# A change to a kernel

A Trainium2 kernel in raw Bass. Each change is traced through the code before it is run; then its result is given, and at the end why.

## The inputs

From the reference program:

~~~python
D_MODEL = 1024
BATCH = 1
SEQ = 1024
DEPTH = 1
CHUNK = 64
Q_BLOCK = 128
D_PLE = 256
D_MIX = D_MODEL
RET_WIDTH = D_MIX // 2
RET_HEADS = 4
RET_HEAD_DIM = RET_WIDTH // RET_HEADS
MLA_HEADS = 4
MLA_NOPE_DIM = 128
MLA_ROPE_DIM = 64
MLA_V_DIM = (D_MIX - RET_WIDTH) // MLA_HEADS
MLA_QK_DIM = MLA_NOPE_DIM + MLA_ROPE_DIM
Q_LORA = 256
KV_LORA = 128
D_FF = -(-8 * D_MODEL // (3 * 256)) * 256
ROPE_BASE = 10000.0
RMS_EPS = 1e-6
GN_EPS = 1e-5
IN_SIZES = (RET_WIDTH, RET_WIDTH, RET_WIDTH, RET_WIDTH, Q_LORA, KV_LORA, MLA_ROPE_DIM)
IN_COLS = sum(IN_SIZES)
IN_SPLITS = tuple(int(v) for v in np.cumsum(IN_SIZES)[:-1])
kernel_name = "hybrid_retention_mla_block"
_drawn_inputs = setup_inputs
def setup_inputs(seed: int = 0) -> dict:
    key = jax.random.key(seed)
    ks = jax.random.split(key, 20)
    f32 = jnp.float32
    def w(k, shape, fan_in):
        return jax.random.normal(k, shape, f32) * (fan_in ** -0.5)
    def gain(k, shape):
        return 1.0 + 0.02 * jax.random.normal(k, shape, f32)
    start = jax.random.randint(ks[2], (BATCH, 1), 0, 4096, dtype=jnp.int32)
    positions = (start + jnp.arange(SEQ, dtype=jnp.int32)[None, :]).astype(jnp.int32)
    return {
        "x": jax.random.normal(ks[0], (BATCH, SEQ, D_MODEL), f32),
        "p": jax.random.normal(ks[1], (DEPTH, BATCH, SEQ, D_PLE), f32),
        "positions": positions,
        "mix_norm_g": gain(ks[3], (DEPTH, D_MODEL)),
        "w_in": w(ks[4], (DEPTH, D_MODEL, IN_COLS), D_MODEL),
        "q_norm_g": gain(ks[5], (DEPTH, Q_LORA)),
        "w_uq": w(ks[6], (DEPTH, Q_LORA, MLA_HEADS * MLA_QK_DIM), Q_LORA),
        "kv_norm_g": gain(ks[7], (DEPTH, KV_LORA)),
        "w_ukv": w(ks[8], (DEPTH, KV_LORA, MLA_HEADS * (MLA_NOPE_DIM + MLA_V_DIM)), KV_LORA),
        "w_o": w(ks[9], (DEPTH, D_MIX, D_MODEL), D_MIX),
        "ffn_norm_g": gain(ks[10], (DEPTH, D_MODEL)),
        "w_ffn_gate": w(ks[11], (DEPTH, D_MODEL, D_FF), D_MODEL),
        "w_ffn_up": w(ks[12], (DEPTH, D_MODEL, D_FF), D_MODEL),
        "w_ffn_down": w(ks[13], (DEPTH, D_FF, D_MODEL), D_FF),
        "ple_norm_g": gain(ks[14], (DEPTH, D_MODEL)),
        "w_ple_gate": w(ks[15], (DEPTH, D_MODEL, D_MODEL), D_MODEL),
        "w_ple_proj": w(ks[16], (DEPTH, D_PLE, D_MODEL), D_PLE),
        "final_norm_g": gain(ks[17], (D_MODEL,)),
    }
def setup_inputs(seed=0):
    import zlib
    import numpy as np
    out = dict(_drawn_inputs(seed))
    spreads = {}
    factors = {'mix_norm_g': 3.549,
     'q_norm_g': 8.0,
     'kv_norm_g': 8.0,
     'ffn_norm_g': 4.538,
     'ple_norm_g': 8.0,
     'final_norm_g': 2.872}
    for name, (base, spread) in spreads.items():
        noise = np.random.default_rng([zlib.crc32(name.encode()), seed]).standard_normal(out[name].shape)
        drawn = base * np.exp(spread * noise) if base else spread * noise
        out[name] = __import__('jax').numpy.asarray(drawn.astype(out[name].dtype))
    for name, factor in factors.items():
        out[name] = (out[name] * factor).astype(out[name].dtype)
    return out
~~~

## The kernel

This version passes the check below. Parts that the changes do not touch are left out, as marked.

~~~python
from contextlib import ExitStack
import numpy as np
import concourse.bass as bass
from concourse import mybir
F32 = mybir.dt.float32
F32R = mybir.dt.float32r
I32 = mybir.dt.int32
ALU = mybir.AluOpType
ACT = mybir.ActivationFunctionType
AXX = mybir.AxisListType.X
P = 128
S = 1024
D = 1024
T = S // P
K = D // P
CHUNK = 64
HEADS = 4
HD = 128
ROPE = 64
QL, KVL = 256, 128
MLA_IN = QL + KVL + ROPE
# ... lines 22 to 26 left out
HALF = 512
# ... lines 28 to 35 left out
C_IDENT, C_INV, C_DEC = 0, P, P + 64
# ... lines 37 to 56 left out
def build(nc, t_in, out):
    ctx = ExitStack()
    with ctx:
# ... lines 60 to 63 left out
        X = sb("X", [P, T * D])
        HTH = sb("HTH", [P, K, S], F32R)
        HTL = sb("HTL", [P, K, S], F32R)
        WF = sb("WF", [P, 20480], F32R)
        RAW = sb("RAW", [P, 4096])
        TMP = sb("TMP", [P, 4096])
        TAB = sb("TAB", [P, 2, T, 64])
        CST = sb("CST", [P, C_END])
# ... lines 72 to 76 left out
        PIH = sb("PIH", [P, 1])
        GNE = sb("GNE", [P, 1])
        ST = sb("ST", [P, 128])
        GK = sb("GK", [P, 3 * K])
# ... lines 81 to 88 left out
        QDEC = GB[:, HALF:2 * HALF]
        def tmp(a, n):
            return TMP[:, a:a + n]
        def bank(b, n=HALF):
            return PS[:, b, 0:n]
        class Norm:
            def __init__(self, name, rows=True, turned=True, split=True):
# ... lines 96 to 99 left out
                if turned:
                    self.turned = sem(name + "_turned")
                if split:
                    self.hi = sem(name + "_hi")
                    self.lo = sem(name + "_lo")
        n_mix, n_ple = Norm("mix", rows=False, turned=False), Norm("ple", rows=False)
        n_ffn, n_out = Norm("ffn", split=False), Norm("final", turned=False, split=False)
        s_att = sem("s_att")
        s_e = [sem(f"s_e{i}") for i in range(4)]
        s_ident, s_const, s_gain, s_gk = sem("s_ident"), sem("s_const"), sem("s_gain"), sem("s_gk")
        s_warm, w_even_hi, w_even_lo = sem("s_warm"), sem("w_even_hi"), sem("w_even_lo")
        s_x = [sem(f"s_x{i}") for i in range(4)]
        s_raw = [sem(f"s_raw{i}") for i in range(4)]
        s_rawb = [sem(f"s_rawb{i}") for i in range(4)]
        w_hi, w_lo = sem("w_hi"), sem("w_lo")
        s_setup, s_tab, s_sin = sem("s_setup"), sem("s_tab"), sem("s_sin")
        lat_done, ckv_out = sem("lat_done"), sem("ckv_out")
        lat_rstd, lat_rows, lat_rope = sem("lat_rstd"), sem("lat_rows"), sem("lat_rope")
        def big(slot, part, k, n=HALF):
            a = slot * 8192 + part * 4096 + k * HALF
            return WF[:, a:a + n]
        def raw(m):
            return RAW[:, (m % 4) * 1024:(m % 4) * 1024 + 1024]
        M_LAT, M_RET, M_WO1, M_FFN = 0, 4, 20, 24
        M_PLE = M_FFN + NG * 6
        def arrived(eng, m, more=0):
            eng.wait_ge(s_raw[m % 4], 16 * (m // 4 + 1) + more)
        def split_hi(e, m, dst, src, more=0):
            arrived(e, m, more * 4)
            nc.scalar.copy(dst, src).then_inc(w_hi, 1)
        def split_lo(e, m, dst, hi, src, more=0):
            e.wait_ge(w_hi, m + 1 + more)
            nc.vector.tensor_tensor(dst, src, hi.bitcast(F32), ALU.subtract).then_inc(w_lo, 1)
# ... lines 133 to 138 left out
        def gained_hi(dst, src, gain):
            return nc.scalar.activation(dst, src, ACT.Copy, scale=gain)
        def gained_lo(dst, src, hi, gain):
            return nc.vector.scalar_tensor_tensor(dst, src, gain, hi.bitcast(F32), ALU.mult, ALU.subtract)
        def mixed_hi(gains, g, c, src, n=HALF):
# ... lines 144 to 146 left out
            last.then_inc(w_hi, 1)
        def mixed_lo(gains, g, c, src, n=HALF):
# ... lines 149 to 152 left out
            last.then_inc(w_lo, 1)
        def product(dst, tile, slot, n=HALF):
            tok = slice(tile * P, tile * P + P)
            for k in range(K):
                w_h, w_l = big(slot, 0, k, n), big(slot, 1, k, n)
                nc.tensor.matmul(dst, HTH[:, k, tok], w_h, start=(k == 0), stop=False)
                nc.tensor.matmul(dst, HTH[:, k, tok], w_l, start=False, stop=False)
                last = nc.tensor.matmul(dst, HTL[:, k, tok], w_h, start=False, stop=(k == K - 1))
            return last
        def norm_squares(e, s, t, col, src, junk):
            nc.scalar.activation(junk, src, ACT.Square, accum_out=ST[:, col + t:col + t + 1]).then_inc(s.squares, 1)
        def norm_rstd(e, s, t, col):
            e.wait_ge(s.squares, t + 1)
            c = ST[:, col + t:col + t + 1]
            r = ST[:, col + 8 + t:col + 9 + t]
# ... lines 168 to 170 left out
        def norm_rows(e, s, t, col, src, dst):
            e.wait_ge(s.rstd, 2 * t + 2)
            r = ST[:, col + 8 + t:col + 9 + t]
            nc.vector.scalar_tensor_tensor(dst, src, r, GB[:, :], ALU.mult, ALU.mult).then_inc(s.normed, 1)
        def norm_turn(e, s, t, src):
            if t >= 2:
                e.wait_ge(s.lo, 2 * t - 2)
            b = 2 * (t % 2)
            for k in range(K):
                last = nc.tensor.transpose(PS[:, b + k // 4, (k % 4) * P:(k % 4) * P + P], src[:, k * P:k * P + P], ident)
            last.then_inc(s.turned, 1)
        def rstd_of(col, t):
            return ST[:, col + 8 + t:col + 9 + t]
        def turned_hi(e, s, t):
            e.wait_ge(s.turned, t + 1)
            for j in range(2):
                src = bank(2 * (t % 2) + j).rearrange("p (k n) -> p k n", k=4)
                nc.scalar.copy(HTH[:, 4 * j:4 * j + 4, t * P:t * P + P], src).then_inc(s.hi, 1)
        def turned_lo(e, s, t):
            for j in range(2):
                e.wait_ge(s.hi, 2 * t + j + 1)
                src = bank(2 * (t % 2) + j).rearrange("p (k n) -> p k n", k=4)
                d = slice(t * P, t * P + P)
                nc.vector.tensor_tensor(HTL[:, 4 * j:4 * j + 4, d], src,
                                        HTH[:, 4 * j:4 * j + 4, d].bitcast(F32), ALU.subtract).then_inc(s.lo, 1)
        TURNED_AT = (2048, 3072, 6144, 7168, None, 2048, 3072, None)
        def rows_turned(t):
            a = TURNED_AT[t]
            x = tmp(2048, 1024) if a is None else X[:, a:a + 1024]
            return x.rearrange("p (k n) -> p k n", k=K)
        def sp_1(e):
            w = t_in["w_in"].rearrange("(k p) n -> p k n", p=P)
            def turned(t):
                if t >= 4:
                    e.wait_ge(s_e[t % 4], 16)
                if t >= 5:
                    e.wait_ge(n_mix.lo, 10 if t == 7 else 2 * (t - 5) + 2)
                e.dma_start(rows_turned(t), t_in["x_turned"][t]).then_inc(s_e[t % 4], 16)
            def rows(t):
                if t >= 2:
                    e.wait_ge(n_mix.squares, t - 1)
                e.dma_start(X3[:, t % 2, :], t_in["x"][t * P:(t + 1) * P, :]).then_inc(s_x[t % 4], 16)
            def weights(k):
                a = k % 2 * MLA_IN
                e.dma_start(raw(k // 2)[:, a:a + MLA_IN],
                            w[:, k, 4 * HALF:4 * HALF + MLA_IN]).then_inc((s_rawb if k % 2 else s_raw)[k // 2], 16)
# ... lines 217 to 231 stand in the diff
            e.dma_start(POS[:, :], t_in["positions"]).then_inc(s_const, 16)
            e.dma_start(GC[:, 0:QL], t_in["q_norm_g"].partition_broadcast(P)).then_inc(s_const, 16)
            e.dma_start(GC[:, QL:QL + KVL], t_in["kv_norm_g"].partition_broadcast(P)).then_inc(s_const, 16)
            turned(4)
            rows(2)
            sp_head_weights(e, 0, 0)
            turned(5)
            sp_head_weights(e, 0, 1)
            rows(3)
            turned(6)
# ... lines 242 to 244 left out
            turned(7)
# ... lines 246 to 250 left out
        LAT_AT = (4, 5, 0, 1, 2, 3, 6, 7)
        def pool_setup(e):
            nc.gpsimd.memset(IDLE, 0.0).then_inc(s_setup, 1)
            nc.gpsimd.memset(NEGH[:, :], -0.5).then_inc(s_setup, 1)
            nc.gpsimd.memset(PIH[:, :], float(np.pi / 2)).then_inc(s_setup, 1)
            nc.gpsimd.memset(GNE[:, :], GN_EPS).then_inc(s_setup, 1)
            e.wait_ge(s_setup, 4)
        def pool_1(e):
            pool_setup(e)
            def latent_rstd(t):
                e.wait_ge(ckv_out, 2 * t + 2)
                q, kv = ST[:, 16 + 2 * t:17 + 2 * t], ST[:, 17 + 2 * t:18 + 2 * t]
# ... lines 263 to 265 left out
                c = ST[:, 32 + 2 * t:34 + 2 * t]
                nc.gpsimd.tensor_tensor(c, ST[:, 16 + 2 * t:18 + 2 * t], NEGH[:, 0:2], ALU.pow).then_inc(lat_rstd, 1)
                e.wait_ge(lat_rstd, 4 * t + 3)
                nc.gpsimd.tensor_tensor(c, c, rstd_of(0, t).to_broadcast([P, 2]), ALU.mult).then_inc(lat_rstd, 1)
            for t in range(T):
                norm_rstd(e, n_mix, t, 0)
                latent_rstd(t)
        def act_1(e):
            def squares(t):
                e.wait_ge(s_x[t % 4], 16 * (t // 4 + 1))
                if t:
                    e.wait_ge(n_mix.squares, t)
                norm_squares(e, n_mix, t, 0, X3[:, t % 2, :], tmp(0, 1024))
            def high(t, k=0, n=K):
                if t == 0 and k:
                    e.wait_ge(s_ident, 16)
                else:
# ... lines 283 to 306 stand in the diff
                if t >= 1:
                    latent_squares(e, t - 1)
                squares(t)
                if 3 <= t <= 6:
                    c = t - 3
                    arrived(e, M_RET + c)
                    e.wait_ge(s_rawb[c], 32)
                    mixed_hi(GK, 0, c, raw(c))
# ... lines 315 to 318 left out
        def latent_squares(e, t):
            e.wait_ge(lat_done, t + 1)
            b = PS[:, LAT_AT[t]]
            if t:
                e.wait_ge(ckv_out, 2 * t)
            e.wait_ge(n_mix.rstd, 2 * t + 2)
            r = rstd_of(0, t)
            nc.scalar.activation(SINK_Q, b[:, 0:QL], ACT.Square, scale=r, accum_out=ST[:, 16 + 2 * t:17 + 2 * t]).then_inc(ckv_out, 1)
            nc.scalar.activation(SINK_KV, b[:, QL:QL + KVL], ACT.Square, scale=r,
                                 accum_out=ST[:, 17 + 2 * t:18 + 2 * t]).then_inc(ckv_out, 1)
# ... lines 329 to 351 left out
        def tables_act(e):
            e.wait_ge(s_tab, N_TAB)
            turns = tmp(1536, 512).rearrange("p (t n) -> p t n", t=T)
            nc.scalar.activation(SIN, COS, ACT.Sin).then_inc(s_sin, 1)
            e.wait_ge(s_sin, 1)
            nc.scalar.activation(COS, turns, ACT.Sin, bias=PIH[:, 0:1], scale=-1.0).then_inc(s_sin, 1)
        def dve_1(e):
            def weights_lo(c):
# ... lines 360 to 383 stand in the diff
                if t == 2:
                    e.wait_ge(s_const, 16 * 4)
                if t in (3, 4):
                    tables_dve(e, t == 3)
                if 3 <= t <= 6:
                    weights_lo(t - 3)
                if t >= 2:
                    latent_rows(e, t - 2)
            for t in range(T - 2, T):
                latent_rows(e, t)
        def latents_rope(e):
            e.wait_ge(lat_rows, 3 * T)
            z = CKV[:, :, QL + KVL:MLA_IN].rearrange("p t (h n) -> p t h n", h=2)
# ... lines 397 to 404 left out
            nc.vector.tensor_copy(CKV[:, :, MLA_IN:HALF], CKV[:, :, QL + KVL:MLA_IN]).then_inc(lat_rope, 1)
        def latent_rows(e, t):
            b = PS[:, LAT_AT[t]]
            e.wait_ge(n_mix.rstd, 2 * t + 2)
            e.wait_ge(ckv_out, 2 * t + 2)
            nc.vector.tensor_scalar(CKV[:, t, QL + KVL:MLA_IN], b[:, QL + KVL:MLA_IN], rstd_of(0, t), None,
                                    ALU.mult).then_inc(lat_rows, 1)
            e.wait_ge(lat_rstd, 4 * t + 4)
            for n, (a, b_end) in enumerate(((0, QL), (QL, QL + KVL))):
                nc.vector.scalar_tensor_tensor(CKV[:, t, a:b_end], b[:, a:b_end], ST[:, 32 + 2 * t + n:33 + 2 * t + n],
                                               GC[:, a:b_end], ALU.mult, ALU.mult).then_inc(lat_rows, 1)
        def idle_products(n):
            for _ in range(n):
                nc.tensor.matmul(bank(7, P), IDLE, IDLE, start=True, stop=True)
# ... lines 419 to 439 stand in the diff
        rot_ab, rot = sem("rot_ab"), sem("rot")
        qk_turned, qk_out, qd_out = sem("qk_turned"), sem("qk_out"), sem("qd_out")
        r_scores, r_probs, r_okv = sem("r_scores"), sem("r_probs"), sem("r_okv")
        r_state = sem("r_state")
        def carried(u):
            return u % T < T - 1
        def states_before(u):
# ... lines 447 to 449 left out
        NR = HEADS * T
# ... lines 451 to 461 left out
        def sp_head_weights(e, h, c):
            w = t_in["w_in"][:, 0:4 * HALF].rearrange("(k p) (s c) -> p k s c", p=P, s=4)
            e.wait_ge(w_lo, 4 * h + c + 1)
            for k in range(2):
                e.dma_start(RAW[:, c * 1024 + k * HALF:c * 1024 + (k + 1) * HALF].rearrange("p (s c) -> p s c", s=4),
                            w[:, 2 * c + k, :, h * HD:(h + 1) * HD]).then_inc((s_rawb if k else s_raw)[c], 16)
        def sp_retention(e):
            for h in range(1, HEADS):
                for c in range(4):
                    sp_head_weights(e, h, c)
        def sp_out_weights(e, half, m0, which):
            w = t_in["w_o"].rearrange("(k p) n -> p k n", p=P)
            for c in which:
                e.wait_ge(w_lo, m0 + c - 3)
                for k in range(2):
                    e.dma_start(raw(m0 + c)[:, k * HALF:(k + 1) * HALF],
                                w[:, 2 * c + k, half * HALF:(half + 1) * HALF]).then_inc((s_rawb if k else s_raw)[c], 16)
# ... lines 479 to 487 left out
        def latents_hi(e, t):
# ... lines 489 to 491 left out
            nc.scalar.copy(CT[0][:, :, t * P:t * P + P],
                           bank(7).rearrange("p (k n) -> p k n", k=4)).then_inc(lat_hi, 1)
        def latents_lo(e, t):
            e.wait_ge(lat_hi, t + 1)
            d = slice(t * P, t * P + P)
# ... lines 497 to 500 left out
        def latent_queries(e, t):
# ... lines 502 to 506 left out
            tok = slice(t * P, t * P + P)
            three(bank(QUERY_BANK[t], 256), [([CT[x][:, k, tok] for x in range(2)], [WR[y][:, k] for y in range(2)])
                                             for k in range(2)]).then_inc(b_q, 1)
        def latent_values(e, t):
            free, count = ((z_out, 2 * NR), (qk_out, NR))[t] if t < 2 else (b_v_out, t - 1)
            e.wait_ge(free, count)
            tok = slice(t * P, t * P + P)
            three(bank(VALUE_BANK[t]), [([CT[x][:, 2, tok] for x in range(2)], WV)]).then_inc(b_v, 1)
        def rotary_turn(e, t):
# ... lines 516 to 519 left out
            for h in range(HEADS):
                last = nc.tensor.transpose(PS[:, TURN_BANK[t], h * P:h * P + P], QS[t % 2][:, h * P:h * P + P], ident)
            last.then_inc(b_turn, 1)
        def rotary_products(e, t):
# ... lines 524 to 526 left out
            z = bank(QUERY_BANK[t], 256).rearrange("p (g n) -> p g n", g=2 * HEADS)
            for x, table in ((QA[t % 2], COS), (QB[t % 2], SIN)):
                w = table[:, t, 0:64:2].unsqueeze(1).to_broadcast([P, 2 * HEADS, 32])
                nc.vector.tensor_tensor(x.rearrange("p (g n) -> p g n", g=2 * HEADS), z, w,
                                        ALU.mult).then_inc(b_ab, 1)
        def rotary_sums(e, t):
            a, b, q = (x[t % 2].rearrange("p (h i n) -> p h i n", h=HEADS, i=2) for x in (QA, QB, QRF))
            e.wait_ge(b_ab, 2 * t + 2)
            if t >= 2:
# ... lines 536 to 542 stand in the diff
            elif t == 1:
# ... lines 544 to 551 stand in the diff
            nc.vector.tensor_tensor(qs[:, :, 64:128], QRF[t % 2].rearrange("p (h n) -> p h n", h=HEADS), qs[:, :, 0:64],
                                    ALU.subtract).then_inc(b_qs, 1)
        def value_rows(e, t):
            e.wait_ge(b_v, t + 1)
            nc.scalar.copy(VALL[:, t], bank(VALUE_BANK[t])).then_inc(b_v_out, 1)
        def rotary_rows(e, t):
            e.wait_ge(b_turn, t + 1)
            nc.scalar.copy(QRA[:, :, t * P:t * P + P],
                           bank(TURN_BANK[t]).rearrange("p (h n) -> p h n", h=HEADS)).then_inc(b_qr, 1)
        def pe_2(e):
            e.wait_ge(s_ident, 32)
            for s in range(NR + 3):
                if s < 5:
                    e.wait_ge(lat_rows, 3 * (1, 3, 4, 6, 7)[s])
                if s < NR:
                    if s % T == 0:
                        e.wait_ge(w_lo, M_RET + 4 * (s // T + 1))
# ... lines 569 to 613 left out
        def act_2(e):
            for s in range(NR + 1):
# ... lines 616 to 627 left out
                if 0 <= u < NR:
# ... lines 629 to 632 left out
                    nc.scalar.copy(QKT[u % 2], bank(B_T, 2 * P)).then_inc(qk_out, 1)
                if s < NR - T and s % 2 == 0:
# ... lines 635 to 638 left out
                    e.wait_ge(s_rawb[c], 16 * (head + 3))
# ... lines 640 to 674 left out
        def dve_2(e):
            e.wait_ge(s_sin, 2)
            e.wait_ge(s_const, 16 * 5)
            for s in range(NR + 3):
# ... lines 679 to 709 left out
                if 0 <= u < NR:
                    e.wait_ge(r_okv, u + 1)
                    nc.vector.bn_stats(ST[:, 68:74], bank(B_O[u % 2], P)).then_inc(gn_stats, 1)
# ... lines 713 to 721 left out
                    nc.vector.bn_aggr(ST[:, 64:66], ST[:, 68:74]).then_inc(gn_stats, 1)
# ... lines 723 to 729 left out
                if s < NR - T and s % 2 == 0:
# ... lines 731 to 733 left out
                    e.wait_ge(w_hi, M_RET + 4 + 4 * head + c + 1)
# ... lines 735 to 742 left out
        b_qh, o_w_hi, o_w_lo = sem("b_qh"), sem("o_w_hi"), sem("o_w_lo")
# ... lines 744 to 759 left out
        QA, QB, QRF = ([RAW[:, a:a + 256], RAW[:, a + 256:a + 512]] for a in (2560, 3072, 3584))
        QS = [QDEC, CST[:, C_DEC:C_DEC + HALF]]
# ... lines 762 to 770 left out
        def sp_3(e):
            e.wait_ge(w_lo, M_WO1)
# ... lines 773 to 785 left out
        def all_heads(width, a, n):
            if width == QK:
                return RAWQ.rearrange("p k (h n) -> p k h n", h=HEADS)[:, :, :, a:a + n]
            return RAW[:, 1536:2560].rearrange("p (h n) -> p h n", h=HEADS)[:, :, a:a + n]
        def latent_weights_hi(e, t):
            if t == 2:
                e.wait_ge(s_att, 64)
                for k in range(2):
                    nc.scalar.copy(WR[0][:, k].rearrange("p (h n) -> p h n", h=HEADS),
                                   all_heads(QK, HD, ROPE)[:, k]).then_inc(b_w, 1)
            if t == 4:
                nc.scalar.copy(WV[0].rearrange("p (h n) -> p h n", h=HEADS), all_heads(2 * HD, HD, HD)).then_inc(b_w, 1)
            if t == 6:
                head_w_hi(e, 0)
        def latent_weights_lo(e, t):
            if t == 2:
                for k in range(2):
                    e.wait_ge(b_w, k + 1)
                    nc.vector.tensor_tensor(WR[1][:, k].rearrange("p (h n) -> p h n", h=HEADS),
                                            all_heads(QK, HD, ROPE)[:, k],
                                            WR[0][:, k].rearrange("p (h n) -> p h n", h=HEADS).bitcast(F32),
                                            ALU.subtract).then_inc(b_w_lo, 1)
            if t == 4:
                e.wait_ge(b_w, 3)
                nc.vector.tensor_tensor(WV[1].rearrange("p (h n) -> p h n", h=HEADS), all_heads(2 * HD, HD, HD),
                                        WV[0].rearrange("p (h n) -> p h n", h=HEADS).bitcast(F32),
                                        ALU.subtract).then_inc(b_w_lo, 1)
            if t == 6:
# ... lines 814 to 835 stand in the diff
        def pe_3a(e):
            for t in range(4, T):
                latent_queries(e, t)
                latent_values(e, t)
                rotary_turn(e, t - 3)
            rotary_turn(e, T - 3)
            e.wait_ge(b_qr, 2)
            head_queries(e, 0, 0)
# ... lines 844 to 846 left out
        def head_w_hi(e, h):
            nc.scalar.copy(WQ[0], RAWQ[:, :, bass.ds(h * QK, HD)]).then_inc(a_w, 1)
            nc.scalar.copy(WK[0], RAW[:, bass.ds(h * 2 * HD + 1536, HD)]).then_inc(a_w, 1)
# ... lines 850 to 855 left out
        def head_queries(e, h, b):
            if b == 0:
                e.wait_ge(a_w_lo, h * 2 + 2)
            blk = slice(b * HALF, (b + 1) * HALF)
            three(bank(2 + b), [([WQ[x][:, k] for x in range(2)], [CT[y][:, k, blk] for y in range(2)])
                                for k in range(2)]).then_inc(a_proj, 1)
        def head_keys(e, h, blocks=(0, 1)):
            for b in blocks:
                blk = slice(b * HALF, (b + 1) * HALF)
                three(bank(b), [(WK, [CT[y][:, 2, blk] for y in range(2)])]).then_inc(a_proj, 1)
        PLACES = ((QT, 2), (QT, 3), (KT, 0), (KT, 1))
        def head_hi(e, h, part, amid=None):
            for n in (2 * part, 2 * part + 1):
                where, b = PLACES[n]
                e.wait_ge(a_proj, h * 4 + n + 1)
                blk = slice((b % 2) * HALF, (b % 2 + 1) * HALF)
                nc.scalar.copy(where[0][:, blk], bank(b)).then_inc(a_hi, 1)
                if amid and n == 0:
                    amid()
                if n == 2:
                    nc.scalar.copy(QR[:, 0:2 * P], rotary(h, slice(0, 2 * P))).then_inc(a_qr, 1)
                    if amid:
                        amid()
            if part == 1:
                if amid:
                    e.wait_ge(b_qr, T)
                nc.scalar.copy(QR[:, 2 * P:S], rotary(h, slice(2 * P, S))).then_inc(a_qr, 1)
        def rotary(h, tok):
            return HTH[:, bass.ds(h, 1), tok].rearrange("p a n -> p (a n)")
# ... lines 885 to 896 left out
        def pe_head(e, h, early, after):
            def scores(t):
# ... lines 899 to 904 left out
                tok = slice(t * P, t * P + P)
# ... lines 906 to 942 left out
        def out_weights_hi(e, h, i):
            e.wait_ge(s_att, h * 32 + 96)
            nc.scalar.copy(WF[:, bass.ds(h * 1024 + 8192 + i * HALF, HALF)], RAWO[:, i * HALF:(i + 1) * HALF]).then_inc(o_w_hi, 1)
        def out_weights_lo(e, h):
            e.wait_ge(o_w_hi, h * 2 + 2)
            nc.gpsimd.tensor_tensor(WF[:, bass.ds(h * 1024 + 12288, 1024)], RAWO,
                                    WF[:, bass.ds(h * 1024 + 8192, 1024)].bitcast(F32), ALU.subtract).then_inc(o_w_lo, 1)
        def act_head(e, h, early, late, after, turned=None):
            def exp(t):
# ... lines 952 to 955 left out
                nc.scalar.activation(dst, score_banks(t), ACT.Exp, bias=ST[:, 76 + t % 2:77 + t % 2],
                                     scale=SCALE, accum_out=ST[:, 78 + t % 2:79 + t % 2]).then_inc(a_exp, 1)
# ... lines 958 to 962 left out
            for t in range(T):
# ... lines 964 to 981 left out
                nc.scalar.copy(PT[t % 2][:, 0:n], src).then_inc(a_pt, 1)
            after()
            out_hi(T - 1)
        def dve_head(e, h, early, after, turned=None):
# ... lines 986 to 997 left out
            def out_lo(t):
                e.wait_ge(a_o_hi, h * T + t + 1)
                d = slice(t * P, t * P + P)
                nc.vector.tensor_tensor(HTL[:, bass.ds(h + 4, 1), d], bank(6 + t % 2, P).unsqueeze(1),
                                        HTH[:, bass.ds(h + 4, 1), d].bitcast(F32), ALU.subtract).then_inc(a_o_lo, 1)
            def divide(t):
                e.wait_ge(a_exp, h * T + t + 1)
                n = (t + 1) * P
                nc.vector.reciprocal(ST[:, 80 + t % 2:81 + t % 2], ST[:, 78 + t % 2:79 + t % 2]).then_inc(a_rec, 1)
                e.wait_ge(a_rec, h * T + t + 1)
                p = tmp((t % 2) * 1024, n)
                nc.vector.tensor_scalar(p, p, ST[:, 80 + t % 2:81 + t % 2], None, ALU.mult).then_inc(a_prob, 1)
# ... lines 1010 to 1093 left out
        def dve_retention_lo(e, tiles):
            for t in tiles:
                e.wait_ge(rt_hi, t + 1)
                d = slice(t * P, t * P + P)
                nc.vector.tensor_tensor(HTL[:, 0:4, d], bank((t + 2) % 4).rearrange("p (k n) -> p k n", k=4),
                                        HTH[:, 0:4, d].bitcast(F32), ALU.subtract).then_inc(rt_lo, 1)
# ... lines 1100 to 1156 left out
        def z_part(which, y, k, n=P):
# ... lines 1158 to 1169 left out
        def sp_4(e):
            e.wait_ge(a_w_lo, 2 * HEADS)
            sp_out_weights(e, 1, M_WO1, (0, 1))
            e.wait_ge(a_vh, 2 * HEADS)
            for t in range(4, T):
                e.dma_start(X3[:, t, :], t_in["x"][t * P:(t + 1) * P, :]).then_inc(s_x[t % 4], 16)
            e.wait_ge(o_w_lo, HEADS)
# ... lines 1177 to 1182 left out
            e.wait_ge(w_lo, M_WO1 + 2)
            sp_gate_up(e, 0)
            e.wait_ge(w_lo, M_WO1 + 4)
# ... lines 1186 to 1193 left out
        def out_product(e, n):
# ... lines 1195 to 1197 left out
            if n == 0:
                e.wait_ge(o_w_lo, HEADS)
# ... lines 1200 to 1207 left out
        def pe_4(e):
            for n in range(2, 2 * T):
                if n == T:
                    e.wait_ge(w_lo, M_WO1 + 4)
# ... lines 1212 to 1214 left out
            def first_block(q, which, ks, last_k):
                dst = two(bank(4 + 2 * q + which))
                for k in ks:
                    w_h, w_l = (z_part(which, y, k) for y in range(2))
# ... lines 1219 to 1223 left out
            low, high = range(0, 4), range(4, K)
            e.wait_ge(f_w_lo, 7)
            e.wait_ge(f_b_lo, 2 * 4)
            first_block(0, 0, range(K), K - 1).then_inc(f_prod, 1)
# ... lines 1228 to 1231 left out
            first_block(0, 1, high, K - 1).then_inc(f_prod, 1)
# ... lines 1233 to 1235 left out
            first_block(1, 1, low, K - 1).then_inc(f_prod, 1)
            first_block(1, 0, high, K - 1).then_inc(f_prod, 1)
            first_block(1, 1, high, K - 1).then_inc(f_prod, 3)
# ... lines 1239 to 1244 left out
        def turn_rows(s, i):
# ... lines 1246 to 1249 left out
            last.then_inc(s.turned, 1)
        def ffn_squares(e, i):
# ... lines 1252 to 1255 left out
            nc.scalar.activation(HTH[:, :, t * P:t * P + P], X3[:, t, :].rearrange("p (k n) -> p k n", k=K), ACT.Square,
                                 accum_out=ST[:, 48 + i:49 + i]).then_inc(n_ffn.squares, 1)
# ... lines 1258 to 1262 left out
        def act_4(e):
            def b_hi(i):
                p = i // 2
                e.wait_ge(n_ffn.turned, i + 1)
                e.wait_ge(n_ffn.squares, i + 1)
                if i % 2 == 0:
                    nc.scalar.copy(pair_cols("B11", 0, p), as_k(bank(0))).then_inc(f_b_hi, 1)
                    nc.scalar.copy(pair_cols("B21", 0, p), as_k(bank(1))).then_inc(f_b_hi, 1)
                    return
                if p < 3:
                    e.wait_ge(f_t_lo, 2 * p)
                    nc.scalar.copy(T_RAW3, bank(2)).then_inc(f_r12, 1)
                    nc.scalar.copy(pair_cols("B22", 0, p), as_k(bank(3))).then_inc(f_b_hi, 1)
                    nc.scalar.copy(pair_cols("B12", 0, p), as_k(bank(2))).then_inc(f_b_hi, 1)
                else:
                    nc.scalar.copy(pair_cols("B12", 0, p), as_k(bank(2))).then_inc(f_b_hi, 1)
                    nc.scalar.copy(pair_cols("B22", 0, p), as_k(bank(3))).then_inc(f_b_hi, 1)
                    e.wait_ge(f_t_lo, 2 * p)
                    e.wait_ge(f_b_lo, 4 * p + 3)
                    nc.scalar.copy(T_RAW3, bank(2)).then_inc(f_r12, 1)
            def t_hi(p):
                for n, name in ((2, "T2"), (4, "T3")):
                    e.wait_ge(f_t, 4 * p + n)
                    nc.scalar.copy(pair_cols(name, 0, p), as_k(t_raw(name, p))).then_inc(f_t_hi, 1)
            for c in range(4):
                e.wait_ge(s_rawb[c], 16 * (HEADS + 2))
# ... lines 1289 to 1291 left out
            for which in range(2):
                nc.scalar.copy(z_part(which, 0, 0, 1024), raw_gu(0, 1024 * which, 1024)).then_inc(f_w_hi, 3 + which)
# ... lines 1294 to 1309 left out
            for p in range(4):
                e.wait_ge(f_t, 4 * p + 1)
                e.wait_ge(f_prod, 3)
                nc.scalar.copy(pair_cols("T1", 0, p), as_k(t_raw("T1", p))).then_inc(f_t_hi, 1)
# ... lines 1314 to 1316 left out
            for p in range(4):
                e.wait_ge(f_prod, 7)
                nc.scalar.copy(pair_cols("T4", 0, p), as_k(t_raw("T4", p))).then_inc(f_t_hi, 1)
        def z_silu(e, q):
            e.wait_ge(n_ffn.turned, T)
# ... lines 1322 to 1327 left out
        def dve_4(e):
# ... lines 1329 to 1340 left out
            def t_sums(p):
                e.wait_ge(n_ffn.turned, 2 * p + 2)
# ... lines 1343 to 1439 left out
        def weight_hi(e, j, name):
# ... lines 1441 to 1447 left out
            nc.scalar.copy(part(name, 0), part_raw(j, name)).then_inc(f_w_hi, 1)
# ... lines 1449 to 1510 left out
        def pe_block(e, j):
            def strassen(name, dst, first):
                e.wait_ge(f_w_lo, split_upto(j, name))
                for k in range(4):
                    w_h, w_l = (part(name, y)[:, k * P:k * P + P] for y in range(2))
# ... lines 1516 to 1557 left out
        def first_product(e, j):
# ... lines 1559 to 1563 left out
            nc.scalar.copy(bank(bank_a(j)), bank(bank_x(j))).then_inc(f_dup, 1)
        def act_block(e, j):
# ... lines 1566 to 1577 left out
            nc.scalar.copy(SUM5, y).then_inc(f_p5, 1)
# ... lines 1579 to 1730 left out
        def sp_moving(e, c, which):
            w = t_in["w_ffn_down"]
            for g in which:
# ... lines 1734 to 1743 left out
                if c < CHUNKS:
                    odd, late = g % 2, g // 2
                    rows = w[c * 4 * P:(c + 1) * 4 * P].rearrange("(a b p) n -> b p a n", a=2, b=2)
                    e.dma_start(as_2(raw(g)), rows[odd, :, :, late * HALF:(late + 1) * HALF]).then_inc(s_raw[g], 16)
                elif g < 2:
                    e.wait_ge(s_rows, 48 * (PAIRS - 1) + 64)
                    ops = HID[1:3, PAIRS - 1] if g else HID[0:4:3, PAIRS - 1]
                    e.dma_start(as_2(raw(g)), ops.rearrange("o p n -> p o n")).then_inc(s_raw[g], 16)
                else:
                    r = NB - 2 + g - 2
                    e.dma_start(raw(g), w[r * P:(r + 1) * P, :]).then_inc(s_raw[g], 16)
        def moving_arrived(e, c, g):
            e.wait_ge(s_raw[g], RAW_BASE + 16 * (c + 1))
        def moving_sum(e, c, n):
            if n == 0:
# ... lines 1759 to 1761 left out
                nc.gpsimd.tensor_tensor(raw(0), raw(2), raw(0), ALU.subtract).then_inc(r_t, 1)
            if n == 1:
# ... lines 1764 to 1769 left out
                nc.gpsimd.tensor_tensor(T_BUF, raw(3), raw(0), ALU.subtract).then_inc(r_t, 1)
            if n == 2:
                e.wait_ge(r_t, 4 * c + 1)
                nc.gpsimd.tensor_tensor(raw(2), raw(3), raw(2), ALU.subtract).then_inc(r_t, 1)
            if n == 3:
# ... lines 1775 to 1777 left out
                nc.gpsimd.tensor_tensor(T_BUF, raw(1), T_BUF, ALU.subtract).then_inc(r_t, 1)
        def ring_hi(e, u):
# ... lines 1780 to 1790 left out
            nc.scalar.copy(ring(u, 1, 0), as_2(moving_raw(u))).then_inc(d_hi, 1)
            done, count = rows_arrived(u)
            e.wait_ge(done, count)
            nc.scalar.copy(ring(u, 0, 0), as_2(rows_raw(u))).then_inc(d_hi, 1)
# ... lines 1795 to 1802 left out
        def pe_step(e, s):
# ... lines 1804 to 1807 left out
            for p in range(4):
# ... lines 1809 to 1818 left out
                for k in range(2):
                    h_h, h_l = (ring(s, 0, y)[:, k, p * P:p * P + P] for y in range(2))
                    w_h, w_l = (ring(s, 1, y)[:, k, :] for y in range(2))
# ... lines 1822 to 1838 left out
        def down_hi(e, n):
            moving_arrived(e, CHUNKS, n)
            e.wait_ge(f_down, 4 * (26 if n < 2 else 28) + 4)
            nc.scalar.copy(down_part(n, 0), raw(n)).then_inc(d_hi, 1)
# ... lines 1843 to 1846 left out
        def pe_down(e, more):
            e.wait_ge(d_lo, STEPS + 4)
            for t in range(T):
                for half in range(2):
# ... lines 1851 to 1856 left out
                    for jj in range(GROUP):
                        h_h, h_l = (down_part(jj, y, t * P, P) for y in range(2))
                        w_h, w_l = (down_part(2 + jj, y, half * HALF, HALF) for y in range(2))
# ... lines 1860 to 1922 left out
        def piece_hi(e, z):
            a, _ = piece_at(z)
            e.wait_ge(s_e[z % 4], 16 * (z // 4 + 3))
            if z == 0:
                e.wait_ge(f_prod, 7 * NB)
            if 2 <= z < 6:
                for i in range(2):
                    x = piece_raw(z)[:, i * HALF:(i + 1) * HALF]
                    gained_hi(x, x, piece_gain(z, i)).then_inc(e_scaled, 1)
                e.wait_ge(e_scaled, 2 * z - 2)
            if z < 6:
                nc.scalar.copy(WF[:, a:a + 1024], piece_raw(z)).then_inc(e_hi, 1)
# ... lines 1935 to 1956 left out
        def sp_piece(e, z):
            if z < 2:
                e.wait_ge(e_lo if z else r_alo, 1)
                e.dma_start(piece_raw(z), t_in["w_ple_proj"][z * P:(z + 1) * P, :]).then_inc(s_e[z % 4], 16)
# ... lines 1961 to 1967 left out
            e.dma_start(piece_raw(z).rearrange("p (k n) -> p k n", k=2),
                        w[:, 2 * c:2 * c + 2, half * HALF:(half + 1) * HALF]).then_inc(s_e[z % 4], 16)
        def sp_6(e):
# ... lines 1971 to 1977 left out
            for t in range(T - 1):
                e.wait_ge(n_out.normed, t + 1)
                e.dma_start(out[t * P:(t + 1) * P, :], raw(t)).then_inc(s_out[t % 4], 16)
# ... lines 1981 to 2141 left out
        def pe_6(e):
            for u in range(2 * T):
                half, t = u // T, u % T
                tok = slice(t * P, t * P + P)
# ... lines 2146 to 2152 left out
                for kh in range(2):
                    e.wait_ge(e_lo, 2 + 4 * half + 2 * kh + 2)
                    for k in range(4):
                        a = GATE_AT[half][kh] + HALF * k
                        w_h, w_l = WF[:, a:a + HALF], WF[:, a + 2048:a + 2048 + HALF]
# ... lines 2158 to 2254 left out
~~~

## The check

Each version is built for the chip and then run in the instruction-level simulator with its race detector on. The run must end, and the outputs must be finite and agree with the reference within bounds. A version can fail by a data race, a semaphore race, a deadlock, NaN or inf, wrong values, a read of memory that it has not written, or a refusal by the build. The simulator fills memory that was never written with NaN and refuses most reads of bytes that still belong to an earlier tile.

## Change 1, to the kernel above

~~~diff
--- before.py
+++ after.py
@@ -217,15 +217,15 @@
             def turned_half(k, arrived_half):
                 e.dma_start(rows_turned(0)[:, k:k + 4], t_in["x_turned"][0][:, k:k + 4]).then_inc(arrived_half, 16)
             turned_half(0, s_e[0])
-            for k in range(4):
+            weights(0)
+            turned(1)
+            for k in range(1, 4):
                 weights(k)
             turned_half(4, s_ident)
             for k in range(4, K):
                 weights(k)
-            turned(1)
-            e.wait_ge(s_e[1], 16)
+            turned(2)
             rows(0)
-            turned(2)
             rows(1)
             turned(3)
             e.dma_start(CST[:, C_INV:C_END], t_in["table"][:, C_INV:C_END]).then_inc(s_const, 16)
@@ -283,24 +283,26 @@
                     e.wait_ge(s_e[t % 4], 16 * (t // 4 + 1))
                 d = slice(t * P, t * P + P)
                 nc.scalar.copy(HTH[:, k:k + n, d], rows_turned(t)[:, k:k + n]).then_inc(n_mix.hi, n // 4)
-            def slices(c):
-                for i in range(2):
-                    e.wait_ge((s_rawb if i else s_raw)[c], 16)
-                    a = 8192 + c * 1024 + i * HALF
-                    gained_hi(WF[:, a:a + MLA_IN], raw(c)[:, i * MLA_IN:(i + 1) * MLA_IN],
-                              GK[:, 2 * c + i:2 * c + i + 1]).then_inc(w_hi if i else w_even_hi, 1)
+            def slices(c, i):
+                e.wait_ge((s_rawb if i else s_raw)[c], 16)
+                a = 8192 + c * 1024 + i * HALF
+                gained_hi(WF[:, a:a + MLA_IN], raw(c)[:, i * MLA_IN:(i + 1) * MLA_IN],
+                          GK[:, 2 * c + i:2 * c + i + 1]).then_inc(w_hi if i else w_even_hi, 1)
             e.dma_start(GK[:, :], t_in["gains"]).then_inc(s_gk, 16)
             e.wait_ge(s_setup, 4)
             nc.scalar.activation(ST[:, 120:121], PIH[:, 0:1], ACT.Square).then_inc(s_warm, 1)
             e.wait_ge(s_gk, 16)
             high(0, 0, 4)
-            slices(0)
-            slices(1)
+            slices(0, 0)
+            high(1, 0, 4)
+            slices(0, 1)
+            slices(1, 0)
+            slices(1, 1)
             high(0, 4, 4)
-            slices(2)
-            slices(3)
-            high(1, 0, 4)
             high(1, 4, 4)
+            for c in (2, 3):
+                slices(c, 0)
+                slices(c, 1)
             for t in range(T):
                 if t + 2 < T:
                     high(t + 2)
@@ -360,24 +362,26 @@
                 e.wait_ge(w_hi, M_RET + c + 1)
                 mixed_lo(GK, 0, c, raw(c))
             def low(t, k=0, n=K):
-                e.wait_ge(n_mix.hi, 2 * t + (k + n) // 4)
+                e.wait_ge(n_mix.hi, k // 2 + t + 1 if t < 2 else 2 * t + 2)
                 d = slice(t * P, t * P + P)
                 nc.vector.tensor_tensor(HTL[:, k:k + n, d], rows_turned(t)[:, k:k + n], HTH[:, k:k + n, d].bitcast(F32),
                                         ALU.subtract).then_inc(n_mix.lo, n // 4)
-            def slices(c):
-                for i in range(2):
-                    a = 8192 + c * 1024 + i * HALF
-                    e.wait_ge(w_hi if i else w_even_hi, c + 1)
-                    gained_lo(WF[:, a + 4096:a + 4096 + MLA_IN], raw(c)[:, i * MLA_IN:(i + 1) * MLA_IN],
-                              WF[:, a:a + MLA_IN], GK[:, 2 * c + i:2 * c + i + 1]).then_inc(w_lo if i else w_even_lo, 1)
+            def slices(c, i):
+                a = 8192 + c * 1024 + i * HALF
+                e.wait_ge(w_hi if i else w_even_hi, c + 1)
+                gained_lo(WF[:, a + 4096:a + 4096 + MLA_IN], raw(c)[:, i * MLA_IN:(i + 1) * MLA_IN],
+                          WF[:, a:a + MLA_IN], GK[:, 2 * c + i:2 * c + i + 1]).then_inc(w_lo if i else w_even_lo, 1)
             low(0, 0, 4)
-            slices(0)
-            slices(1)
+            slices(0, 0)
+            low(1, 0, 4)
+            slices(0, 1)
+            slices(1, 0)
+            slices(1, 1)
             low(0, 4, 4)
-            slices(2)
-            slices(3)
-            low(1, 0, 4)
             low(1, 4, 4)
+            for c in (2, 3):
+                slices(c, 0)
+                slices(c, 1)
             for t in range(T):
                 if t + 2 < T:
                     low(t + 2)
@@ -419,21 +423,20 @@
         def pe_1(e):
             e.wait_ge(s_setup, 1)
             idle_products(18)
-            def first_tile(dst):
-                for k in range(K):
-                    w_h, w_l = big(1, 0, k, MLA_IN), big(1, 1, k, MLA_IN)
+            for k in range(K):
+                w_h, w_l = big(1, 0, k, MLA_IN), big(1, 1, k, MLA_IN)
+                e.wait_ge(w_hi if k % 2 else w_even_hi, k // 2 + 1)
+                for t in range(2):
+                    dst, tok = bank(LAT_AT[t], MLA_IN), slice(t * P, t * P + P)
                     if k % 4 == 0:
-                        e.wait_ge(n_mix.hi, k // 4 + 1)
-                    e.wait_ge(w_hi if k % 2 else w_even_hi, k // 2 + 1)
-                    nc.tensor.matmul(dst, HTH[:, k, 0:P], w_h, start=(k == 0), stop=False)
-                    if k % 4 == 0:
-                        e.wait_ge(n_mix.lo, k // 4 + 1)
-                    nc.tensor.matmul(dst, HTL[:, k, 0:P], w_h, start=False, stop=False)
+                        e.wait_ge(n_mix.lo, k // 2 + t + 1)
+                    nc.tensor.matmul(dst, HTH[:, k, tok], w_h, start=(k == 0), stop=False)
+                    nc.tensor.matmul(dst, HTL[:, k, tok], w_h, start=False, stop=False)
                     e.wait_ge(w_lo if k % 2 else w_even_lo, k // 2 + 1)
-                    last = nc.tensor.matmul(dst, HTH[:, k, 0:P], w_l, start=False, stop=(k == K - 1))
-                return last
-            first_tile(bank(LAT_AT[0], MLA_IN)).then_inc(lat_done, 1)
-            for t in range(1, T):
+                    last = nc.tensor.matmul(dst, HTH[:, k, tok], w_l, start=False, stop=(k == K - 1))
+                    if k == K - 1:
+                        last.then_inc(lat_done, 1)
+            for t in range(2, T):
                 e.wait_ge(n_mix.lo, 2 * t + 2)
                 product(bank(LAT_AT[t], MLA_IN), t, 1, MLA_IN).then_inc(lat_done, 1)
         z_proj, z_out = sem("z_proj"), sem("z_out")
@@ -536,7 +539,7 @@
                 e.wait_ge(b_qs, t - 1)
             nc.gpsimd.tensor_tensor(q[:, :, 0], a[:, :, 0], b[:, :, 1], ALU.subtract).then_inc(b_rot, 1)
             nc.gpsimd.tensor_tensor(q[:, :, 1], a[:, :, 1], b[:, :, 0], ALU.add).then_inc(b_rot, 1)
-        def rotary_high(e, t):
+        def rotary_high(e, t, engine):
             e.wait_ge(b_rot, 2 * t + 2)
             if t == 0:
                 e.wait_ge(qd_out, NR)
@@ -544,8 +547,8 @@
                 e.wait_ge(r_probs, NR)
             else:
                 e.wait_ge(b_turn, t - 1)
-            nc.scalar.copy(QS[t % 2].rearrange("p (h n) -> p h n", h=HEADS)[:, :, 0:64].bitcast(F32R),
-                           QRF[t % 2].rearrange("p (h n) -> p h n", h=HEADS)).then_inc(b_qh, 1)
+            high = QS[t % 2].rearrange("p (h n) -> p h n", h=HEADS)[:, :, 0:64].bitcast(F32R)
+            engine(high, QRF[t % 2].rearrange("p (h n) -> p h n", h=HEADS)).then_inc(b_qh, 1)
         def rotary_low(e, t):
             e.wait_ge(b_qh, t + 1)
             qs = QS[t % 2].rearrange("p (h n) -> p h n", h=HEADS)
@@ -814,22 +817,25 @@
                 head_w_lo(e, 0)
         def act_3a(e):
             for t in range(2, T):
-                rotary_high(e, t - 2)
-                value_rows(e, t)
+                if t < T - 1:
+                    rotary_high(e, t - 2, nc.scalar.copy)
                 if t >= 4:
                     rotary_rows(e, t - 4)
-            rotary_high(e, T - 2)
+                if t == T - 1:
+                    nc.scalar.activation(ST[:, 120:121], PIH[:, 0:1], ACT.Exp).then_inc(s_warm, 1)
+                value_rows(e, t)
             rotary_rows(e, T - 4)
-            rotary_high(e, T - 1)
             rotary_rows(e, T - 3)
-            nc.scalar.activation(ST[:, 120:121], PIH[:, 0:1], ACT.Exp).then_inc(s_warm, 1)
             head_hi(e, 0, 0, lambda: rotary_rows(e, T - 2))
         def dve_3a(e):
             for t in range(4, T):
                 rotary_products(e, t)
+                if t == T - 1:
+                    rotary_high(e, t - 2, nc.vector.tensor_copy)
                 rotary_low(e, t - 2)
-            rotary_low(e, T - 2)
-            rotary_low(e, T - 1)
+            for t in (T - 2, T - 1):
+                rotary_high(e, t, nc.vector.tensor_copy)
+                rotary_low(e, t)
         def pool_3a(e):
             for t in range(3, T):
                 rotary_sums(e, t)
~~~

### Trace

1. Hunks in order.
- SP: `turned(1)` moves up behind `weights(0)`, `turned(2)` moves before `rows(0)`, and `e.wait_ge(s_e[1], 16)` goes. Touches X, RAW, s_e, s_ident, s_x.
- ACT `act_1`: `slices(c, i)` takes one half at a time; `high(1, 0, 4)` moves between `slices(0, 0)` and `slices(0, 1)`, and `high(1, 4, 4)` before c = 2. Touches HTH, WF, n_mix.hi, w_hi, w_even_hi.
- DVE `dve_1`: the same order for `low` and `slices`, with a new n_mix.hi count. Touches HTL, WF, n_mix.lo, w_lo, w_even_lo.
- PE `pe_1`: tiles 0 and 1 interleave over k into banks 4 and 5; lat_done.
- `rotary_high` gains an engine argument; calls 5, 6, 7 go to DVE; b_qh, QS, QRF.
- `act_3a`/`dve_3a`: value_rows, rotary_rows and the Exp warm-up change order.

2. SP start. Turned tiles 0 to 3 land at X columns 2048, 3072, 6144 and 7168, each 1024 wide. `rows(0)` writes X 0:1024 and `rows(1)` 1024:2048. These are disjoint, so the removed s_e[1] wait did not protect bytes here. Each s_e[i] gets one DMA until `turned(4)`, which waits for its semaphore at 16 first.

3. n_mix.hi by hand. ACT increments in this order: high(0,0,4) gives 1, high(1,0,4) gives 2, high(0,4,4) gives 3, high(1,4,4) gives 4. DVE waits `k // 2 + t + 1`: low(0,0) needs 1, low(1,0) needs 2, low(0,4) needs 3, low(1,4) needs 4. From t = 2 the count is 2t+2 = 6, and high(2) adds two to reach 6. The new formula matches.

4. n_mix.lo by hand on DVE: low(0,0,4) gives 1, low(1,0,4) gives 2, low(0,4,4) gives 3, low(1,4,4) gives 4. In the old order a value of 2 meant that both halves of tile 0 were finished. Now it means the first halves of tiles 0 and 1. Every consumer of n_mix.lo needs rereading.

5. PE consumer. At k = 0 the waits are 1 (t = 0) and 2 (t = 1); at k = 4 they are 3 and 4. These agree with step 4, and each low follows its high through the n_mix.hi wait. w_h is covered by `w_hi`/`w_even_hi` at k//2+1, and w_l by the lo pair. The two open accumulation groups lie in banks 4 and 5; the Trainium skill's PSUM page makes the clearing by a first matmul local to one bank, so they do not disturb one another. For t = 2 the wait is 6, which needs low(2). This consumer is sound.

6. SP consumer: `turned(t)` has `e.wait_ge(n_mix.lo, 10 if t == 7 else 2 * (t - 5) + 2)`, unchanged.
- t = 5: waits for 2, then writes `rows_turned(5)`. `TURNED_AT[5]` is 2048, so it writes X 2048:3072, the bytes of `rows_turned(0)`.
- t = 6: waits for 4 and writes 3072:4096, tile 1's bytes; 4 means all four lows are done.
- t = 7: waits for 10, tile 4's TMP bytes; low(4) gives exactly 10.
So t = 5 is open: at 2, `low(0, 4, 4)` has still to read `rows_turned(0)[:, 4:8]`, X 2560:3072.

7. Does another wait ahead of `turned(5)` on SP cover that read? SP runs turned(4), rows(2), sp_head_weights(0, 0), turned(5).
- `turned(4)` and `turned(5)` wait for s_e[0] and s_e[1] at 16, which are load completions only.
- `rows(2)` waits for n_mix.squares at 1, squares(0) on ACT. Before it in ACT order stand high(0,4,4), high(1,4,4), slices 2 and 3, and high(2). This orders the ACT read of tile 0's second half. Those ACT calls wait on s_raw, s_rawb, s_e, s_ident and s_x, never on DVE.
- `sp_head_weights(e, 0, 0)` waits `w_lo` at 1. That increment belongs to DVE `slices(0, 1)`, which stands before slices(1,0), slices(1,1) and low(0,4,4).
The latest DVE instruction known to be complete is therefore `slices(0, 1)`; three DVE instructions, low(0,4,4) last, remain unordered.

8. The conflict is thus a DMA write of X 2048:3072 against a DVE read of X 2560:3072 with no semaphore path. Does timing hide it? ACT has four further slices, high(2) and squares(0) to do, so DVE will often be ahead. That is no ordering: the engines run independently and synchronise only through semaphores, as the Trainium skill's architecture page says. If the DMA came first, the low part of tile 0 would be computed from tile 5's rows.

9. Remaining SP reuse. `sp_head_weights(0, 0)` overwrites RAW 0:1024 after w_lo = 1; raw(0)'s readers slices(0,0) and slices(0,1) precede it in DVE order, and their ACT counterparts were awaited through w_even_hi and w_hi. For c = 1, w_lo = 2 follows slices(1,1). These hold.

10. b_qh now has two writers. ACT supplies counts 1 to 5 (`rotary_high` 0 to 4). DVE at t = 6 runs rotary_low(4), which waits for 5, before rotary_high(5) makes 6; 7 and 8 follow in DVE order. No increment can substitute for another. The DVE copy reads SBUF QRF and writes SBUF QS viewed as F32R, legal operands for it.

11. Deadlock in `act_3a`: at t = 7 rotary_rows(3) needs b_turn 4, from PE's t = 6 trip, whose latent_values(6) needs b_v_out 5, i.e. value_rows(4), issued by ACT at t = 4. At t = 5, rotary_rows(1) needs b_turn 2, behind latent_values(4) with b_v_out 3, from value_rows(2). The printed waits contain no cycle; the waits inside `rotary_turn` and `latent_queries` are partly left out.

12. Weighing: the arithmetic of the new order is consistent on ACT, DVE and PE, but the SP wait for tile 0's buffer still uses the old meaning of n_mix.lo = 2. Values may well come out right on the simulated timing, while the race detector should report the unordered DMA write and `low(0, 4, 4)` read. The forecast is a data race on X columns 2560:3072.

Verdict before the run: it fails with a data race (chance of passing: 8 in 100).

### Result

The version failed with a data race.

~~~text
RaceCondition: Single-core race (core 0)
WRITE(X) without proper synchronization with prior op READ(X) which is DVE instruction #7, but this WRITE is only synchronized with DVE instructions through #4. The current op is SDMA packets on HWDGE queue of SP (qSPDynamicHW) engines 0,1,2,3,4,5,6,7,8,9,10,11,12,13,14,15 (#23 on engine 0).
Prior Instruction I-3897 : DVE TensorTensor wait:S[mix_hi]>=3 out=[dt.float32r@HTL_set+4096:[[8192, 128], [1024, 4], [1, 128]]] in=[dt.float32@X_set+2560:[[8192, 128], [1, 512]], dt.float32@HTH_set+4096:[[8192, 128], [1024, 4], [1, 128]]] op=AluOpType.subtract  update:S[mix_lo]++1
Current Instruction I-80 :  SP DMACopy wait:S[mix_lo]>=2 out=[dt.float32@X_set+2048:[[8192, 128], [1, 1024]]] in=[dt.float32@in_x_turned_set+655360:[[1024, 128], [1, 1024]]] queue=qSPDynamicHW mode=Copy oob_is_err=True cce_op=AluOpType.bypass single_packet=False ant_dge_precooked=True  update:S[s_e1]+=16
~~~

## Trying a fix

Steps 6 to 8 found it. I-80 is `turned(5)` with `S[mix_lo]>=2`; I-3897 is `low(0, 4, 4)`, DVE #7; `slices(0, 1)` is #4. The repair must make SP wait for the third n_mix.lo increment; counts 4 and 10 stay.

~~~diff
--- before.py
+++ after.py
@@ -205,5 +205,5 @@
                     e.wait_ge(s_e[t % 4], 16)
                 if t >= 5:
-                    e.wait_ge(n_mix.lo, 10 if t == 7 else 2 * (t - 5) + 2)
+                    e.wait_ge(n_mix.lo, (3, 4, 10)[t - 5])
                 e.dma_start(rows_turned(t), t_in["x_turned"][t]).then_inc(s_e[t % 4], 16)
             def rows(t):
~~~

Count 3 is made by `low(0, 4, 4)` itself, the last reader of X 2560:3072, so `turned(5)` then follows every reader of tile 0. No cycle arises: that low needs only loads issued before `turned(5)`. The main risk is a second fault in the reordered `act_3a`, where `b_qr` no longer implies the same `value_rows` and left-out waits may rely on it. The early part looks sound, so passing is likelier than not. Chance of passing: 77 in 100.

The patched version passed the check.

The pass confirms that three increments suffice for `turned(5)`; the patched version was not run on a chip. It cures the fault and adds no surplus order: the third increment is that of the last reader of tile 0's buffer, and 4 and 10 are unchanged. All of the change stays; only the load's start before that read is given up. The forecast's doubt about `b_qr` guessed at left-out waits, and the simulator found no fault there.

## Why change 1 failed

The rule that decides the case is in the Trainium skill's architecture page: engines run in parallel and synchronise only through semaphores. A wait for at least a count therefore covers the instructions ordered before the increments that must have arrived for the count to be reached, and by itself nothing more.

Before the change, `low(0, 0, 4)` and `low(0, 4, 4)` made the first two increments of `n_mix.lo`, so the same wait for 2 covered both reads of tile 0. A chip has no other order here either; an early DMA could make `low(0, 4, 4)` read tile 5's rows for the second half of tile 0's low part. How often that would happen was not measured.

The trace in hindsight. The forecast before the run was right. Step 7 decided it: it found `slices(0, 1)` to be the last DVE instruction that SP knows complete, with three after it. Steps 4 and 6, which hold too, supplied the changed meaning of 2 and the shared bytes.

Step 8's "DVE will often be ahead" is a guess about timing, not run. Step 11 rested partly on left-out lines in `rotary_turn` and `latent_queries`; the patched version, which keeps the change's order of `act_3a`, finished without a deadlock, which settles that doubt for the simulator.

To carry over. When the increments of a counting semaphore are reordered, recompute for every waiter, including a DMA queue outside the diff that reuses the buffer, which instructions its unchanged count now covers.
